# A change to a kernel

A Trainium2 kernel in raw Bass. Each change is traced through the code before it is run; then its result is given, and at the end why.

## The inputs

From the reference program:

~~~python
D_MODEL = 1024
BATCH = 1
SEQ = 512
DEPTH = 1
HEAD_DIM = D_MODEL // 16
RET_HEADS = 8
NSA_HEADS = 8
NSA_KV_GROUPS = 2
HEADS_PER_GROUP = NSA_HEADS // NSA_KV_GROUPS
RET_WIDTH = RET_HEADS * HEAD_DIM
NSA_WIDTH = NSA_HEADS * HEAD_DIM
MIX_WIDTH = RET_WIDTH + NSA_WIDTH
KV_WIDTH = NSA_KV_GROUPS * HEAD_DIM
RET_CHUNK = 128
RET_ROPE_BASE = 10000.0
NSA_ROPE_BASE = 500000.0
ROPE_DIM = HEAD_DIM // 4
CMP_BLOCK = 32
CMP_STRIDE = 16
CMP_HIDDEN = 256
SLC_BLOCK = 64
SLC_TOPK = 16
WINDOW = 512
NSA_QBLK = 64
NEG = -1e30
BIG = 1e9
EPS = 1e-6
SPLITS = (RET_WIDTH, RET_WIDTH, RET_WIDTH, RET_WIDTH, NSA_WIDTH, 6 * KV_WIDTH, 3 * NSA_HEADS, NSA_WIDTH)
PROJ_WIDTH = sum(SPLITS)
MEM_LEN = 256
CONV_CH = 512
CONV_GROUPS = 8
CONV_WIDTH = 3
MOBA_HEADS = 8
MOBA_HEAD_DIM = 64
MOBA_WIDTH = MOBA_HEADS * MOBA_HEAD_DIM
MOBA_BLOCK = 256
MOBA_TOPK = 3
MOBA_QCHUNK = 16
MEM_HEADS = 4
MEM_HEAD_DIM = 128
MEM_WIDTH = MEM_HEADS * MEM_HEAD_DIM
N_BRANCH = 3
IN_COLS = sum(IN_SPLITS)
def setup_inputs(seed=0):
    out = dict(first_inputs(seed))
    for name, value in second_inputs(seed + 1).items():
        if name != "x":
            out[name + "_2"] = value
    return out
def setup_inputs(seed=0):
    import zlib
    import numpy as np
    out = dict(_drawn_inputs(seed))
    spreads = {}
    factors = {'g_post': 2.691,
     'cmp_pe_k': 8.0,
     'cmp_pe_v': 6.545,
     'g_mix_2': 3.185,
     'b_gate_2': 8.0,
     'conv_b_2': 26.444,
     'moba_q_gain_2': 32.975,
     'moba_k_gain_2': 32.206,
     'g_mem_2': 8.0,
     'memq_gain_2': 8.0,
     'memk_gain_2': 8.0,
     'g_ffn_2': 16.209,
     'ffn_conv_b_2': 22.848}
    for name, (base, spread) in spreads.items():
        noise = np.random.default_rng([zlib.crc32(name.encode()), seed]).standard_normal(out[name].shape)
        drawn = base * np.exp(spread * noise) if base else spread * noise
        out[name] = __import__('jax').numpy.asarray(drawn.astype(out[name].dtype))
    for name, factor in factors.items():
        out[name] = (out[name] * factor).astype(out[name].dtype)
    return out
~~~

## The kernel

This version passes the check below. Parts that the changes do not touch are left out, as marked.

~~~python
from contextlib import ExitStack
import numpy as np
import concourse.bass as bass
from concourse import mybir
ALU = mybir.AluOpType
ACT = mybir.ActivationFunctionType
F32 = mybir.dt.float32
F32R = mybir.dt.float32r
BF16 = mybir.dt.bfloat16
I32 = mybir.dt.int32
AX_X = mybir.AxisListType.X
P = 128
S = 512
D = 1024
NT = S // P
H = 8
DH = 64
MEM = 256
MH, MDH = 4, 128
KT = D // P
NCMP = 31
DFF = 2816
EPS = 1e-6
NEG = -1e30
TWO_PI_A = 6.28125
TWO_PI_B = float(np.float32(np.float16(2 * np.pi - TWO_PI_A)))
TWO_PI_C = float(2 * np.pi - TWO_PI_A - TWO_PI_B)
ROUND = 12582912.0
NF_RET, NF_NSA = 32, 8
NF = NF_RET + NF_NSA
C_INV, C_VSC, C_XI, C_TRI = 0, NF, NF + 8, NF + 16
C_ID = C_TRI + P
C_DEC = C_ID + P
C_CMPB = C_DEC + 4
C_ROW = C_CMPB + NT * 32
CST = C_ROW + NT
N_CONST, N_PARAM = 5, 2
COLS = (("b_ada", 24), ("g_pre", 8), ("g_post", 8), ("b_gate", 24), ("conv_w", 12), ("conv_b", 4), ("gq", 1),
        ("gk", 1), ("gmq", 1), ("gmk", 1), ("ffw", 88), ("cpe", 32), ("ca", 8), ("cb", 8), ("cg", 8), ("eps", 1),
        ("epsg", 1))
N_COLS = sum(n for _, n in COLS[:12])
def columns(a):
    tile = lambda v: v.reshape(-1, P).T
    pair = lambda v: np.tile(v, 2)[:, None]
    parts = [tile(a["b_ada"][0]), tile(a["g_pre"][0]), tile(a["g_post"][0]), tile(a["b_gate_2"]),
             tile(a["conv_w_2"].reshape(-1)), tile(a["conv_b_2"]), pair(a["moba_q_gain_2"]),
             pair(a["moba_k_gain_2"]), a["memq_gain_2"][:, None], a["memk_gain_2"][:, None],
             tile(a["ffn_conv_w_2"].reshape(-1)), tile(a["ffn_conv_b_2"]), tile(a["cmp_pe_k"].reshape(-1)),
             tile(a["cmp_pe_v"].reshape(-1))]
    return np.ascontiguousarray(np.concatenate(parts, axis=1))
# ... lines 51 to 76 left out
FFN_GROUPS = [4, 4, 4, 4, 4, 2]
class Plan:
    def __init__(self):
        self.beats, self.steps, self.units, self.src = [], [], [], []
    def panel(self, name, form, cols, srcs, tiles=4, base=0, n=512, **more):
        first = len(self.beats)
        for i, s in enumerate(srcs):
            self.units.append(s)
            for j in range(tiles):
                self.beats.append(dict(name=name, form=form, u=len(self.units) - 1, j=j, n=n,
                                       first=i == 0, last=i == len(srcs) - 1,
                                       kts=[(base[i] + q, q) for q in range(4)], steps=[], mid=[],
                                       unit_first=j == 0, bank=j, **more))
        return first
    def step(self, start, mid=False, **s):
        s["k"] = len(self.steps)
        self.steps.append(s)
        self.beats[start]["mid" if mid else "steps"].append(s["k"])
        return s["k"]
def segments(family):
    for a in range(0, H, 4):
        for e in range(2):
            for h in (a + e, a + e + 2):
                yield [(h, 3, 0)]
                yield [(h, 0, 0), (h, 2, P)]
            yield [(a + e, 1, 0), (a + e + 2, 1, 2 * P)]
def make_plan():
    pl = Plan()
    step, beats = pl.step, pl.beats
    b0 = {}
    for name, c0, n in PANELS1:
        b0[name] = pl.panel(name, "A", c0, [("w_in", 512 * i, c0, n) for i in range(2)], base=[0, 4], n=n)
    for j in range(NT):
        step(b0["N1"] + 4 + j, kind="tr", to="n1", j=j, nb=4, beat=b0["N1"] + 4 + j)
    for c in range(2):
        step(b0["N2"] + c, kind="gp", c=c)
    step(b0["N2"] + 2, kind="nop")
    for j in range(NT):
        step(b0["N2"] + 4 + j, kind="tr", to="n2", j=j, nb=2, beat=b0["N2"] + 4 + j)
    step(b0["NQ"], kind="nop")
    pl.cmv = step(b0["NQ"] + 1, kind="cmv")
    step(b0["NQ"] + 2, kind="hid")
    step(b0["NQ"] + 3, kind="kct")
    for j in range(NT):
        step(b0["NQ"] + 4 + j, kind="tr", to="nq", j=j, nb=4, beat=b0["NQ"] + 4 + j)
    step(b0["RQ"], kind="gates")
    todo = [dict(kind="cmp", j=t) for t in range(NT)]
    for br in range(2):
        todo += [dict(kind="sm", fam="nsa", br=br, segs=s) for s in segments("nsa")]
    at = b0["RQ"] + 1
    while at < b0["NG"] + 3:
        b = beats[at]
        if todo:
            step(at, mid=True, **todo.pop(0))
        if not b["last"] and todo:
            step(at, **todo.pop(0))
        if b["name"] in ("RQ", "RK") and b["last"]:
            step(at, kind="tr", to=b["name"].lower(), j=b["j"], nb=4, beat=at)
        at += 1
    while todo:
        step(b0["NG"] + 3, **todo.pop(0))
    step(b0["NG"] + 3, kind="nop")
    step(b0["NG"] + 3, kind="nop")
    ret = [dict(kind="ret", j=n, half=h) for n in range(NT) for h in range(2)]
    at = b0["NG"] + 4
    for n in range(NT):
        for h in range(2):
            step(at, kind="ret", j=n, half=h)
            if beats[at]["name"] == "NG":
                step(at, kind="trh", src="att", j=at - b0["NG"] - 4, kt=12, beat=at)
            at += 1
        if n:
            step(at - 1, kind="gn", j=n - 1)
    step(at, kind="nop")
    step(at, kind="gn", j=3)
    for j in range(NT):
        step(b0["RG"] + 4 + j, kind="trh", src="ret", j=j, kt=8, beat=b0["RG"] + 4 + j)
    wo = [pl.panel("WO", "A", c, [("w_out", 512 * i, 512 * c, 512) for i in (1, 0)], base=[12, 8], c=c)
          for c in range(2)]
    step(wo[0], mid=True, kind="nop")
    step(wo[0] + 1, kind="mnorm", j=0)
    step(wo[0] + 2, kind="mnorm", j=1)
    for i in range(2):
        for half in range(2):
            step(wo[0] + 3 + i, mid=half == 0, kind="trh", src="mem", j=i, half=half, kt=4 * half)
    step(wo[0] + 5, kind="nop")
    mk = pl.panel("MK", "A", 0, [("w_mem", 512 * i, 0, 512) for i in range(2)], tiles=2, base=[0, 4])
    mv = pl.panel("MV", "A", 1, [("w_mem", 512 * i, 512, 512) for i in range(2)], tiles=2, base=[0, 4])
    w4 = wo[1] + 4
    def j1(j):
        return dict(kind="j1", j=j, beat=w4 + j)
    def j2(j):
        return dict(kind="j2", j=j, which=0)
    def th(j, half):
        return dict(kind="trh", src="x", j=j, half=half, kt=8 + 4 * half)
    for at, mid, s in ((w4, 0, j1(0)), (w4 + 1, 0, j1(1)), (w4 + 2, 1, j2(0)), (w4 + 2, 0, j1(2)),
                       (w4 + 3, 1, j2(1)), (w4 + 3, 0, j1(3)), (mk, 1, th(0, 0)), (mk, 0, th(0, 1)),
                       (mk + 1, 1, j2(2)), (mk + 1, 0, th(1, 0)), (mk + 2, 1, th(1, 1)), (mk + 2, 0, j2(3)),
                       (mk + 3, 1, th(2, 0)), (mk + 3, 0, th(2, 1)), (mv, 1, th(3, 0)), (mv, 0, th(3, 1))):
        step(at, mid=bool(mid), **s)
    for j in range(2):
        step(mv + 1 + j, mid=True, kind="qn", src="MK", j=j, nh=MH, beat=mk + 2 + j)
        step(mv + 1 + j, kind="tr", to="mk", j=j, nb=4, beat=mk + 2 + j)
    step(mv + 3, kind="nop")
    e0 = {}
    for name, form, c0 in PANELS2:
        e0[name] = pl.panel(name, form, c0, [("w_in_2", 512 * i, c0, 512) for i in range(2)], base=[8, 12])
    for name in ("Q", "K", "QM"):
        for j in range(NT):
            b = e0[name] + 4 + j
            step(b, kind="qn", src=name, j=j, nh=MH if name == "QM" else H, beat=b)
            step(b, kind="tr", to=name, j=j, nb=4, beat=b)
        step(b + 1, kind="nop")
    branches = [("conv", 0, 0), ("mem", 2, 4), ("moba", 1, 0)]
    g0 = {}
    for i, (name, gi, base) in enumerate(branches):
        for c in range(2):
            col = GATE0 + D * gi + 512 * c
            g0[name, c] = pl.panel("G", "B", col, [("w_in_2", 512 * q, col, 512) for q in range(2)],
                                   base=[8, 12], gi=gi, c=c)
            pl.panel("B", "B", c, [("w_br_" + name, 0, 512 * c, 512)], base=[base], i=i, c=c)
    todo = []
    for t in range(NT):
        todo += [dict(kind="sm", fam="mem", segs=[(2 * a, t, 0), (2 * a + 1, t, MEM)]) for a in range(2)]
        todo += [dict(kind="nop"), dict(kind="trh", src="ymem", j=t, kt=4)]
    todo += [dict(kind="sm", fam="moba", segs=s) for s in segments("moba")]
    todo += [dict(kind="nop")] * 2
    todo += [dict(kind="trh", src="ymoba", j=t, kt=0) for t in range(NT)] + [dict(kind="nop")]
    at = e0["CC"] + 1
    while len(todo) > 5:
        step(at, **todo.pop(0))
        if beats[at]["name"] == "CC" or todo[0]["kind"] == "nop":
            step(at, **todo.pop(0))
        at += 1
    assert at < g0["conv", 0] + 8
    at = g0["mem", 0]
    while todo:
        step(at, **todo.pop(0))
        at += 1
    w2 = [pl.panel("WY", "A", c, [("w_o", 512 * i, 512 * c, 512) for i in range(2)], base=[4, 8], c=c)
          for c in range(2)]
    w4 = w2[1] + 4
    for j in range(NT):
        step(w4 + j, kind="j2", j=j, which=1, beat=w4 + j)
        if j:
            for half in range(2):
                step(w4 + min(j + 1, 3), kind="trh", src="x2", j=j - 1, half=half, kt=12 if half == 0 else 0)
    for half in range(2):
        step(w4 + 3, kind="trh", src="x2", j=3, half=half, kt=12 if half == 0 else 0)
    step(w4 + 3, kind="nop")
    def up(g):
        act, ch, n = (4, 8)[g % 2], sum(FFN_GROUPS[:g]), FFN_GROUPS[g] * P
        if FFN_GROUPS[g] == 4:
            for name, c0 in (("UA", 0), ("UB", DFF)):
                pl.panel(name, "B", 0, [("w_up", 512 * i, c0 + ch * P, n) for i in range(2)], base=[12, 0], ch=ch,
                         act=act)
        else:
            f = pl.panel("UX", "B", 0, [("w_up2", 512 * i, ch * P, n) for i in range(2)], base=[12, 0], ch=ch,
                         act=act, packed=True)
            for b in beats[f:]:
                b["name"] = "UA" if b["j"] < 2 else "UB"
    def down(g):
        act, ch = (4, 8)[g % 2], sum(FFN_GROUPS[:g]) * P
        if FFN_GROUPS[g] == 4:
            for c in range(2):
                pl.panel("DN", "A", c, [("w_down", ch, 512 * c, 512)], base=[act], c=c, final=False)
        else:
            pl.units.append(("w_down2", ch, 0, 0))
            for c in range(2):
                for j in range(NT):
                    beats.append(dict(name="DN", form="A", u=len(pl.units) - 1, j=j, n=512, first=True, last=True,
                                      kts=[(act + q, 2 * q + c) for q in range(2)], steps=[], mid=[], bank=j,
                                      unit_first=c == 0 and j == 0, c=c, final=True))
# ... lines 250 to 257 left out
def has(s, phase):
    kind = s["kind"]
    return phase in {
        "nop": (), "tr": ("turn", "take"), "gp": ("turn", "take"), "trh": ("turn", "take"), "cmv": ("rows",),
        "hid": ("scores", "probs", "turn", "take"), "kct": ("turn", "take"), "gates": ("probs",),
        "cmp": ("scores", "rows", "probs", "turn", "take", "values", "out"),
        "sm": ("scores", "rows", "probs", "turn", "take", "values", "out"),
        "ret": ("scores", "rows", "turn", "take", "values", "out") if s.get("j") != 3 else
        ("scores", "rows", "values", "out"),
        "gn": ("rows", "probs"), "mnorm": ("probs", "take"), "j1": ("probs", "take"), "j2": ("probs", "take"),
        "qn": ("rows", "probs", "take"),
    }[kind]
def finish_plan(pl):
    pl.count = {}
    for phase in ("scores", "rows", "probs", "turn", "values", "out"):
        n, at = 0, []
# ... lines 274 to 276 left out
        pl.count[phase] = at
    for who in ("act", "dve"):
        n, at = 0, []
# ... lines 280 to 283 left out
    n, at = 0, []
# ... lines 285 to 299 left out
    pl.unit_end = {}
    for b in pl.beats:
        pl.unit_end[b["u"]] = b["b"]
    last = {}
# ... lines 304 to 313 left out
    pl.src_of_beat = {}
    pl.src_mem = {}
# ... lines 316 to 332 left out
def kib(arena, a, n):
    return arena[:, a * 256:(a + n) * 256]
def build(nc, t_in, out):
    pl = make_plan()
    beats, steps, units, count = pl.beats, pl.steps, pl.units, pl.count
    NU = len(units)
    with ExitStack() as ctx:
        def sb(name, shape, dt=F32):
            return ctx.enter_context(nc.sbuf_tensor(name, shape, dt))
        def ps(name):
            return ctx.enter_context(nc.psum_tensor(name, [P, 512], F32))
        def sem(name):
            return ctx.enter_context(nc.semaphore(name))
        raw = sb("raw", [P, 2, 2048])
        w_hi = sb("w_hi", [P, 2, 4, 512], F32R)
        w_lo = sb("w_lo", [P, 2, 4, 512], F32R)
# ... lines 349 to 356 left out
        gp = sb("gp", [P, D])
# ... lines 358 to 364 left out
        def view(start, size, pat=None, **kw):
            v = kib(arena, start, size)
            return v.rearrange(pat, **kw) if pat else v
# ... lines 368 to 386 left out
        src = view(64, 4, "p (s n) -> p s n", s=2)
# ... lines 388 to 414 left out
        x1_dram = nc.dram_tensor("x1_scratch", [S, D], F32).ap()
        CI = {}
        at = 0
# ... lines 418 to 460 left out
        hi_ready = sem("hi_ready")
        lo_ready = sem("lo_ready")
# ... lines 463 to 485 left out
        def wait_beat(eng, b):
            eng.wait_ge(beat_done, b + 1)
        def wait_evac(eng, b):
            if beats[b]["evac"] == "act":
                eng.wait_ge(evac_act, beats[b]["evac_n"])
            else:
                eng.wait_ge(evac_dve, beats[b]["evac_n"])
        def wait_taken(eng, k):
            if steps[k]["kind"] == "sm":
                eng.wait_ge(taken_act, count["take_act"][k])
            else:
                eng.wait_ge(taken_dve, count["take_dve"][k])
        def wait_probs_slot(eng, k):
            if k < 2:
                return
            s = steps[k - 2]
            if s["kind"] == "ret":
                eng.wait_ge(values_ready, count["values"][k - 2])
            elif s["kind"] in ("sm", "cmp", "hid"):
                eng.wait_ge(turned, count["turn"][k - 2])
        def wait_region(eng, kt, upto):
            for b in reversed(beats[:upto + 1]):
                if any(a == kt for a, _ in b["kts"]):
                    wait_beat(eng, b["b"])
                    return
# ... lines 511 to 527 left out
        def wait_activations(pe, b):
            if b["b"] < NT:
                pe.wait_ge(h_taken, 2 * b["j"] + 2)
            for kind in ("step", "beat"):
                found = [w[2] for a, _ in b["kts"] for w in writers.get(a, []) if w[0] < b["b"] and w[1] == kind and
                         (kind == "beat" or b["form"] == "B" or w[3] == b["j"])]
                if found and max(found) > waited.get(kind, -1):
                    waited[kind] = max(found)
                    if kind == "step":
                        wait_taken(pe, max(found))
                    else:
                        wait_evac(pe, max(found))
        DVE_TAB, DVE_RMS, DVE_X = 1, 2, 3
# ... lines 541 to 545 left out
        with nc.Block() as block:
            @block.sync
            def _(sp):
                n = 0
                which = consts_in
                def load(dst, s):
                    nonlocal n
                    n += 16
                    sp.dma_start(dst, s).then_inc(which, 16)
                load(cst[:], t_in["cst"])
                load(posi[:, 0:4], t_in["positions"].rearrange("a (t p) -> p (a t)", p=P))
                load(cols[:, 0:N_COLS], t_in["cols"])
                for g in range(2):
                    load(posi[32 * g:32 * g + NCMP, 4:5],
                         t_in["positions"][0, 31:512].rearrange("(n s) -> n s", s=1)[0:481:16])
                sp.dma_start(crow, t_in["c"].broadcast_to([P, D])).then_inc(crow_in, 16)
                sp.dma_start(x0, t_in["x"].rearrange("a (t p) d -> p (a t) d", p=P)).then_inc(x_in, 16)
                ada = t_in["ada_t"].rearrange("(c m p) k -> p c m k", m=2, p=P)
                def load_ada(i):
                    sp.dma_start(ada_t[:, ada_slot[i]], ada[:, i]).then_inc(ada_in[ada_slot[i]], 16)
                for i in range(8):
                    if i >= 4:
                        sp.wait_ge(ada_used, i - 3)
                    if i == 6:
                        sp.dma_start(raw[:, 0], t_in["weights"][0]).then_inc(raw_in[0], 16)
                    load_ada(i)
                sp.dma_start(raw[:, 1], t_in["weights"][1]).then_inc(raw_in[1], 16)
                for i in range(8, 12):
                    if i == 11:
                        sp.wait_ge(ada_used, 8)
                    load_ada(i)
                assert n == 16 * N_CONST
                which = params_in
                for v, kv in enumerate("kv"):
                    load(w2s[:, v], t_in["cmp_w2_" + kv].rearrange("a (m p) n -> p (a m) n", p=P))
                assert n == 16 * (N_CONST + N_PARAM)
                wst = t_in["weights"]
                with sp.Fori(1, NU // 2) as i:
                    for s in range(2):
                        sp.wait_ge(lo_ready, i * 2 - 1 + s)
                        sp.dma_start(raw[:, s], wst[bass.ds(i * 2 + s, 1)].rearrange("a p n -> p (a n)")).then_inc(
                            raw_in[s], 16)
                if NU % 2:
                    sp.wait_ge(lo_ready, NU - 2)
                    sp.dma_start(raw[:, 0], wst[NU - 1]).then_inc(raw_in[0], 16)
                for j in range(NT):
                    b = [b for b in beats if b["name"] == "DN" and b["final"] and b["c"] == 1 and b["j"] == j][0]
                    wait_evac(sp, b["b"])
                    sp.dma_start(out.rearrange("a (t p) d -> p (a t) d", p=P)[:, j], x2[:, j]).then_inc(out_saved, 16)
                sp.wait_ge(out_saved, 16 * NT)
            @block.gpsimd
            def _(pool):
                def low(s, n):
                    pool.wait_ge(hi_ready, n)
                    nc.gpsimd.tensor_tensor(w_lo[:, s].rearrange("p k n -> p (k n)"), raw[:, s],
                                            w_hi[:, s].rearrange("p k n -> p (k n)").bitcast(F32),
                                            ALU.subtract).then_inc(lo_ready, 1)
                low(0, 1)
                for n in range(2 * NT):
                    j, half = divmod(n, 2)
                    pool.wait_ge(stage_high, n + 1)
                    kt, q = slice(4 * half, 4 * half + 4), slice(P * j, P * j + P)
                    nc.gpsimd.tensor_tensor(a_lo[:, kt, q], stage[:, n % 4], a_hi[:, kt, q].bitcast(F32),
                                            ALU.subtract).then_inc(h_taken, 1)
                low(1, 2)
                with pool.Fori(1, NU // 2) as i:
                    for s in range(2):
                        low(s, i * 2 + 1 + s)
                if NU % 2:
                    low(0, NU)
            @block.tensor
            def _(pe):
                for n in range(2 * NT):
                    j, half = divmod(n, 2)
                    pe.wait_ge(ready_act, j + 3)
                    for q in range(4):
                        mm = pe.transpose(xbank[n][:, P * q:P * q + P],
                                          x0[:, j, 512 * half + P * q:512 * half + P * q + P], ident)
                    mm.then_inc(ready_pe, 1)
                def projection(b):
                    if b["unit_first"]:
                        pe.wait_ge(lo_ready, b["u"] + 1)
                    if b["first"]:
                        if b["bank_prev"] is not None:
                            wait_evac(pe, b["bank_prev"])
                    wait_activations(pe, b)
                    s = b["u"] % 2
                    n = b["n"]
                    dst = pj[b["bank"]][:, 0:n] if b["form"] == "A" else pj[b["bank"]][:]
                    last = len(b["kts"]) - 1
                    for i, (a, q) in enumerate(b["kts"]):
                        if i == (last + 1) // 2:
                            for k in b["mid"]:
                                step(k)
                        if b["form"] == "A":
                            st = (a_hi[:, a, P * b["j"]:P * b["j"] + P], a_lo[:, a, P * b["j"]:P * b["j"] + P])
                            mv = (w_hi[:, s, q, 0:n], w_lo[:, s, q, 0:n])
                        else:
                            st = (w_hi[:, s, q, P * b["j"]:P * b["j"] + P], w_lo[:, s, q, P * b["j"]:P * b["j"] + P])
                            mv = (a_hi[:, a], a_lo[:, a])
                        for z, (x, y) in enumerate(((0, 0), (0, 1), (1, 0))):
                            mm = pe.matmul(dst, st[x], mv[y], start=b["first"] and i == 0 and z == 0,
                                           stop=b["last"] and i == last and z == 2)
                    mm.then_inc(beat_done, 1)
                bank_user = {}
                def wait_score_bank(k):
                    p = bank_user.get(k % 2)
                    if p is not None:
                        if steps[p]["kind"] == "trh":
                            wait_taken(pe, p)
                        elif has(steps[p], "probs"):
                            pe.wait_ge(probs_ready, count["probs"][p])
                        else:
                            pe.wait_ge(rows_ready, count["rows"][p])
                    else:
                        pe.wait_ge(h_taken, 2 * NT)
                    bank_user[k % 2] = k
                def heads(s, h):
                    if s["fam"] == "mem":
                        return (slice(0, P), qmT[:, h], kmT[:, h], vm[:, :, MDH * h:MDH * h + MDH])
                    p = slice(DH * (h % 2), DH * (h % 2) + DH)
                    if s["fam"] == "moba":
                        return p, qT[:, h // 2], kT[:, h // 2], vmo[:, :, DH * h:DH * h + DH]
                    g = h // 4
                    v = (vsel, vwin)[s["br"]]
                    return p, nqT[:, h // 2], ncT[:, 2 * s["br"] + g], v[:, :, DH * g:DH * g + DH]
                def ready_inputs(k):
                    s = steps[k]
                    to = {"nsa": "nq", "mem": "QM", "moba": "QM"}.get(s.get("fam")) or {"cmp": "nq", "ret": "rk"}[
                        s["kind"]]
                    wait_taken(pe, max(p for p in range(k) if steps[p].get("to") == to))
                    names = {"sm": {"nsa": "NQ", "moba": "V", "mem": "MV"}.get(s.get("fam")), "ret": "RV",
                             "cmp": "NQ"}.get(s["kind"])
                    bb = [b for b in beats if b["name"] == names and b["last"]][-1]
                    wait_evac(pe, bb["b"])
# ... lines 681 to 718 left out
                def turn(k):
# ... lines 720 to 725 left out
                    else:
                        for p in range(k - 1, -1, -1):
                            if has(steps[p], "turn") and steps[p]["kind"] != "trh":
                                wait_taken(pe, p)
                                break
                    if kind == "gp":
                        pe.wait_ge(ready_dve, DVE_X)
                        for q in range(4):
                            mm = pe.matmul(pt[:, P * q:P * q + P], gate[:, 4 * s["c"] + q], ident, start=True,
                                           stop=True)
                    elif kind == "tr":
                        if steps[k - 1]["kind"] == "qn":
                            wait_taken(pe, k - 1)
                        wait_evac(pe, s["beat"])
                        t = rk[:, s["j"]] if s["to"] == "rk" else src[:, s["slot"]]
                        for q in range(s["nb"]):
                            mm = pe.transpose(pt[:, P * q:P * q + P], t[:, P * q:P * q + P], ident)
                    elif kind == "trh":
                        t = {"att": lambda: att[:, s["j"]], "ret": lambda: rk[:, s["j"]],
                             "mem": lambda: memr[:, s["j"], 512 * s["half"]:],
                             "x": lambda: xn[:, s["j"] % 2, 512 * s["half"]:],
                             "x2": lambda: xn[:, s["j"] % 2, 512 * s["half"]:],
                             "ymem": lambda: src[:, s["slot"]], "ymoba": lambda: ymo[:, s["j"]]}[s["src"]]()
                        if s["src"] in ("att", "ret"):
                            wait_evac(pe, s["beat"])
                        elif s["src"] in ("mem", "x", "x2"):
                            p = max(p for p in range(k) if steps[p]["kind"] in ("mnorm", "j2") and
# ... lines 753 to 792 left out
                def values(k):
# ... lines 794 to 802 left out
                    if s["kind"] == "ret":
                        pe.wait_ge(rows_ready, count["rows"][k])
                        if s["j"]:
                            wait_taken(pe, max(p for p in range(k) if steps[p]["kind"] == "ret" and
                                               steps[p]["half"] == s["half"]))
                        e = DH * s["half"]
# ... lines 809 to 832 left out
                def step(k):
                    scores(k)
                    if k >= 2:
                        values(k - 2)
                    if k >= 1:
                        turn(k - 1)
# ... lines 839 to 843 left out
            def _(act):
                marks = {}
                def link(ins):
                    marks["c"] = marks.get("c", 0) + 1
                    ins.then_inc(chain_act, 1)
                    act.wait_ge(chain_act, marks["c"])
                def done(ins, s, key):
                    marks[key] = marks.get(key, 0) + 1
                    ins.then_inc(s, 1)
                    act.wait_ge(s, marks[key])
                A = nc.scalar.activation
                def high(u):
                    act.wait_ge(raw_in[u % 2], 16 * (u // 2 + 1))
                    if u >= 2:
                        wait_beat(act, pl.unit_end[u - 2])
                    done(A(w_hi[:, u % 2].rearrange("p k n -> p (k n)"), raw[:, u % 2], ACT.Copy), hi_ready, "hi")
                act.wait_ge(crow_in, 16)
                done(A(crow, crow, ACT.Silu), ready_act, "r")
                act.wait_ge(ready_dve, DVE_TAB)
                link(A(rope_s[:], rope_s[:], ACT.Sin))
                link(A(rope_c[:], rope_c[:], ACT.Sin))
                act.wait_ge(x_in, 16)
# ... lines 866 to 870 left out
                for j in range(NT):
                    done(A(x0[:, j], x0[:, j], ACT.Copy, scale=rr[:, j:j + 1]), ready_act, "r")
                high(0)
                for n in range(2 * NT):
                    j, half = divmod(n, 2)
                    act.wait_ge(stage_ready, n + 1)
                    done(A(a_hi[:, 4 * half:4 * half + 4, P * j:P * j + P], stage[:, n % 4], ACT.Copy),
                         stage_high, "sh")
                high(1)
                def probs(k):
                    s = steps[k]
                    if not has(s, "probs"):
                        return
                    kind = s["kind"]
                    if kind == "sm":
                        act.wait_ge(rows_ready, count["rows"][k])
                        wait_probs_slot(act, k)
                        for i, (h, t, o) in enumerate(s["segs"]):
                            n = MEM if s["fam"] == "mem" else P * (t + 1)
                            ins = A(prob[:, k % 2, o:o + n], sc[k % 2][:, o:o + n], ACT.Exp,
                                    bias=nmax[:, k % 4, i:i + 1], accum_out=rsum[:, k % 4, i:i + 1])
                            if i < len(s["segs"]) - 1:
                                link(ins)
                        done(ins, probs_ready, "p")
                    elif kind == "cmp":
                        act.wait_ge(rows_ready, count["rows"][k])
                        done(A(prob[:, k % 2, 0:256], prob[:, k % 2, 0:256], ACT.Exp), probs_ready, "p")
                    elif kind == "hid":
                        act.wait_ge(scores_ready, count["scores"][k])
                        link(A(probT[:, k % 2, 0:128], sc[k % 2][:, 0:128], ACT.Silu))
                        hv = prob[:, k % 2].rearrange("p (m g r n) -> p m g r n", m=2, g=2, r=4)
                        sv = sc[k % 2][:, 128:256].rearrange("p (m g n) -> p m g n", m=2, g=2)
                        link(A(hv[:, 0], sv[:, 0].unsqueeze(2).broadcast_to([P, 2, 4, 32]), ACT.Silu))
                        done(A(hv[:, 1], sv[:, 1].unsqueeze(2).broadcast_to([P, 2, 4, 32]), ACT.Silu),
                             probs_ready, "p")
                    elif kind == "gates":
                        wait_evac(act, max(b["b"] for b in beats if b["name"] == "N2"))
                        done(A(glog[:], glog[:], ACT.Tanh, scale=0.5), probs_ready, "p")
                    elif kind == "gn":
                        act.wait_ge(rows_ready, count["rows"][k])
                        done(A(gvar[:, s["j"]], gvar[:, s["j"]], ACT.Sqrt, bias=CI["epsg"], scale=1.0 / DH),
                             probs_ready, "p")
                    elif kind in ("mnorm", "j1", "j2"):
                        if kind == "mnorm":
                            act.wait_ge(mem_in, 16)
                            t = memr[:, s["j"]]
                        elif kind == "j1":
                            wait_evac(act, s["beat"])
                            t = yo[:, s["j"]]
                        elif s["which"] == 0:
                            wait_taken(act, max(p for p in range(k) if steps[p]["kind"] == "j1" and
                                                steps[p]["j"] == s["j"]))
                            t = x1[:, s["j"]]
                        else:
                            wait_evac(act, s["beat"])
                            t = x2[:, s["j"]]
                        rms = norm[:, s["norm"]:s["norm"] + 1]
                        link(A(dump, t, ACT.Square, accum_out=rms))
                        done(A(rms, rms, ACT.Sqrt, bias=CI["eps"], scale=1.0 / D),
                             probs_ready, "p")
                    elif kind == "qn":
                        act.wait_ge(rows_ready, count["rows"][k])
                        n, w = s["nh"], S // s["nh"]
                        done(A(qsd[:, s["slot"], 0:n], qss[:, s["slot"], 0:n], ACT.Sqrt, bias=CI["eps"],
                               scale=1.0 / w), probs_ready, "p")
                def take(k):
                    s = steps[k]
                    if s["kind"] not in ("sm", "trh"):
                        return
                    act.wait_ge(turned, count["turn"][k])
                    if s["kind"] == "trh":
                        wait_region(act, s["kt"], s["in_beat"] - s["mid"])
                        done(A(a_hi[:, s["kt"]:s["kt"] + 4, P * s["j"]:P * s["j"] + P],
                               sc[k % 2][:].rearrange("p (b n) -> p b n", b=4), ACT.Copy), high_taken, "h")
                        return
                    done(A(probT[:, k % 2], pt[:], ACT.Copy), taken_act, "t")
                def step(k):
                    probs(k)
                    if k >= 1:
                        take(k - 1)
                        s = steps[k - 1]
                        if s["kind"] == "tr" and s["to"] == "n1" and s["j"] == NT - 1:
                            wait_taken(act, k - 1)
                            for l in range(2):
                                for g in range(2):
                                    act.dma_start(cblk[DH * l:DH * l + DH, :, g, 0:S - l],
                                                  kvT[DH * g:DH * g + DH, :, l:S]).then_inc(gather_in, 16)
                last_nsa = max(s["k"] for s in steps if s.get("fam") == "nsa")
                for b in beats:
# ... lines 960 to 1026 left out
                    if name == "WO" and b["last"] and b["c"] == 0 and b["j"] == 0:
                        wait_evac(act, max(q["b"] for q in beats if q["name"] == "RG"))
                        act.dma_start(x1, t_in["x"].rearrange("a (t p) d -> p (a t) d", p=P)).then_inc(xres_in, 16)
                    if name == "MV" and b["last"] and b["j"] == 1:
# ... lines 1031 to 1038 left out
            def _(dve):
                V = nc.vector
                marks = {}
                def link(ins):
                    marks["c"] = marks.get("c", 0) + 1
                    ins.then_inc(chain_dve, 1)
                    dve.wait_ge(chain_dve, marks["c"])
                def done(ins, s, key):
                    marks[key] = marks.get(key, 0) + 1
                    ins.then_inc(s, 1)
                    dve.wait_ge(s, marks[key])
                def split(kt, q, value, s, key):
                    link(V.tensor_copy(a_hi[:, kt, q], value))
                    done(V.tensor_tensor(a_lo[:, kt, q], value, a_hi[:, kt, q].bitcast(F32), ALU.subtract), s, key)
# ... lines 1053 to 1075 left out
                def adaln(i):
                    s = ada_slot[i]
                    dve.wait_ge(ada_in[s], 16 * ada_slot[:i + 1].count(s))
                    for m in range(2):
                        col = CI[("cb", "ca", "cg")[i // 4]][:, 2 * (i % 4) + m:2 * (i % 4) + m + 1]
                        ins = V.tensor_tensor_reduce(out=ada_t[:, s, m], in0=ada_t[:, s, m], in1=crow,
                                                     scale=1.0, scalar=0.0, op0=ALU.mult, op1=ALU.add,
                                                     accum_out=col)
                        if m == 0:
                            link(ins)
                    done(ins, ada_used, "ada")
# ... lines 1087 to 1113 left out
                done(V.memset(vbd.rearrange("p g r n -> p (g r n)"), 0.0), ready_dve, "r")
                def rotate(dst, s, nh, w, half, c, sn, scale_first=None):
                    a = s[:, :, 0:2 * half].rearrange("p h (t f) -> p h t f", t=2)
                    n = nh * 2 * half
                    np_ = s.shape[0]
                    bc = c.unsqueeze(1).unsqueeze(1).broadcast_to([np_, nh, 2, half])
                    bs = sn.unsqueeze(1).unsqueeze(1).broadcast_to([np_, nh, 2, half])
                    tc_ = tmp[0:np_, 0, 0:n].rearrange("p (h t f) -> p h t f", h=nh, t=2)
                    ts_ = tmp[0:np_, 1, 0:n].rearrange("p (h t f) -> p h t f", h=nh, t=2)
                    link(V.tensor_tensor(tc_, a, bc, ALU.mult))
                    link(V.tensor_tensor(ts_, a, bs, ALU.mult))
                    link(V.tensor_tensor(dst[:, :, 0:half], tc_[:, :, 0], ts_[:, :, 1], ALU.subtract))
                    return V.tensor_tensor(dst[:, :, half:2 * half], ts_[:, :, 0], tc_[:, :, 1], ALU.add)
                def h3(ap, w):
                    return ap.rearrange("p (h d) -> p h d", d=w)
                def src_slot(b):
                    s = pl.src_of_beat[b["b"]]
                    if s["slot_prev"] is not None:
                        dve.wait_ge(turned, count["turn"][s["slot_prev"]])
                    return src[:, s["slot"]], s["slot"]
# ... lines 1134 to 1140 left out
                    def e(ins):
                        done(ins, evac_dve, "e")
# ... lines 1143 to 1236 left out
                def rows(k):
# ... lines 1238 to 1278 left out
                    elif kind == "qn":
                        wait_evac(dve, s["beat"])
                        done(V.reduce_sum(qss[:, s["slot"], 0:s["nh"]], h3(tmp[:, s["slot"]], S // s["nh"]),
                                          axis=AX_X), rows_ready, "s")
# ... lines 1283 to 1334 left out
                def take(k):
# ... lines 1336 to 1339 left out
                    def f(ins):
                        done(ins, taken_dve, "t")
# ... lines 1342 to 1357 left out
                            f(V.tensor_copy({"nq": nqT, "rq": rqT, "rk": rkT}[to][:, :, q], p4))
# ... lines 1359 to 1366 left out
                    elif kind == "trh":
                        kt = slice(s["kt"], s["kt"] + 4)
                        dve.wait_ge(high_taken, count["high"][k])
                        f(V.tensor_tensor(a_lo[:, kt, q], sc[k % 2][:].rearrange("p (b n) -> p b n", b=4),
                                          a_hi[:, kt, q].bitcast(F32), ALU.subtract))
# ... lines 1372 to 1431 left out
                def step(k):
                    rows(k)
                    if k >= 2:
                        outputs(k - 2)
                    if k >= 1:
                        take(k - 1)
# ... lines 1438 to 1443 left out
def pack(unit, w):
    name, r, c, n = unit
    u = np.zeros((P, 4, 512), np.float32)
    if name == "w_up2":
        for i, c0 in enumerate((c, DFF + c)):
            u[:, :, n * i:n * i + n] = w["w_up"][r:r + 512, c0:c0 + n].reshape(4, P, n).transpose(1, 0, 2)
    elif name == "w_down2":
        u[:] = w["w_down"][r:r + 2 * P].reshape(2, P, 2, 512).transpose(1, 0, 2, 3).reshape(P, 4, 512)
    else:
        u[:, :, 0:n] = w[name][r:r + 512, c:c + n].reshape(4, P, n).transpose(1, 0, 2)
    return u.reshape(P, 2048)
_INS = ["x", "c", "positions", "cmp_w1_k", "cmp_w2_k", "cmp_w1_v", "cmp_w2_v", "mem_2", "g_mem_2",
        "g_mix_2", "g_ffn_2"]
def kernel(**inputs):
# ... lines 1458 to 1471 left out
    for name, v in arrays.items():
        named[f"in_{name}"] = v
        t_in[name] = nc.dram_tensor(f"in_{name}", v.shape, mybir.dt.from_np(v.dtype), kind="ExternalInput").ap()
    out = nc.dram_tensor("out", (1, S, D), F32, kind="ExternalOutput").ap()
# ... lines 1476 to 1480 left out
~~~

## The check

Each version is built for the chip and then run in the instruction-level simulator with its race detector on. The run must end, and the outputs must be finite and agree with the reference within bounds. A version can fail by a data race, a semaphore race, a deadlock, NaN or inf, wrong values, a read of memory that it has not written, or a refusal by the build. The simulator fills memory that was never written with NaN and refuses most reads of bytes that still belong to an earlier tile.

## Change 1, to the kernel above

~~~diff
--- before.py
+++ after.py
@@ -100,44 +100,51 @@
                 yield [(h, 3, 0)]
                 yield [(h, 0, 0), (h, 2, P)]
             yield [(a + e, 1, 0), (a + e + 2, 1, 2 * P)]
+def spread(pl, todo, b, mid, last, last_mid, also=()):
+    places = []
+    while (b, -mid) <= (last, -last_mid):
+        places.append((b, mid))
+        b, mid = (b, 0) if mid else (b + 1, 1)
+    n = 0
+    for i, place in enumerate(places):
+        while n < len(todo) and n * len(places) // len(todo) <= i:
+            pl.step(place[0], mid=bool(place[1]), **todo[n])
+            n += 1
+        if place in also:
+            pl.step(place[0], mid=bool(place[1]), **also[place])
 def make_plan():
     pl = Plan()
     step, beats = pl.step, pl.beats
     b0 = {}
     for name, c0, n in PANELS1:
         b0[name] = pl.panel(name, "A", c0, [("w_in", 512 * i, c0, n) for i in range(2)], base=[0, 4], n=n)
-    for j in range(NT):
-        step(b0["N1"] + 4 + j, kind="tr", to="n1", j=j, nb=4, beat=b0["N1"] + 4 + j)
+    def turns(name, to, nb):
+        for j in range(NT):
+            b = b0[name] + 4 + j
+            step(b + 1, mid=True, kind="tr", to=to, j=j, nb=nb, beat=b)
+    turns("N1", "n1", 4)
+    step(b0["N2"] + 1, mid=True, kind="nop")
     for c in range(2):
-        step(b0["N2"] + c, kind="gp", c=c)
-    step(b0["N2"] + 2, kind="nop")
-    for j in range(NT):
-        step(b0["N2"] + 4 + j, kind="tr", to="n2", j=j, nb=2, beat=b0["N2"] + 4 + j)
-    step(b0["NQ"], kind="nop")
+        step(b0["N2"] + 2, mid=c == 0, kind="gp", c=c)
+    step(b0["N2"] + 3, kind="nop")
+    turns("N2", "n2", 2)
+    step(b0["NQ"] + 1, mid=True, kind="nop")
     pl.cmv = step(b0["NQ"] + 1, kind="cmv")
     step(b0["NQ"] + 2, kind="hid")
     step(b0["NQ"] + 3, kind="kct")
-    for j in range(NT):
-        step(b0["NQ"] + 4 + j, kind="tr", to="nq", j=j, nb=4, beat=b0["NQ"] + 4 + j)
+    turns("NQ", "nq", 4)
     step(b0["RQ"], kind="gates")
     todo = [dict(kind="cmp", j=t) for t in range(NT)]
     for br in range(2):
         todo += [dict(kind="sm", fam="nsa", br=br, segs=s) for s in segments("nsa")]
-    at = b0["RQ"] + 1
-    while at < b0["NG"] + 3:
-        b = beats[at]
-        if todo:
-            step(at, mid=True, **todo.pop(0))
-        if not b["last"] and todo:
-            step(at, **todo.pop(0))
-        if b["name"] in ("RQ", "RK") and b["last"]:
-            step(at, kind="tr", to=b["name"].lower(), j=b["j"], nb=4, beat=at)
-        at += 1
-    while todo:
-        step(b0["NG"] + 3, **todo.pop(0))
+    also = {}
+    for name in ("RQ", "RK"):
+        for j in range(NT):
+            b = b0[name] + 4 + j
+            also[b + 1, 1] = dict(kind="tr", to=name.lower(), j=j, nb=4, beat=b)
+    spread(pl, todo, b0["RQ"] + 1, 1, b0["NG"] + 2, 0, also)
+    step(b0["NG"] + 3, mid=True, kind="nop")
     step(b0["NG"] + 3, kind="nop")
-    step(b0["NG"] + 3, kind="nop")
-    ret = [dict(kind="ret", j=n, half=h) for n in range(NT) for h in range(2)]
     at = b0["NG"] + 4
     for n in range(NT):
         for h in range(2):
@@ -149,17 +156,17 @@
             step(at - 1, kind="gn", j=n - 1)
     step(at, kind="nop")
     step(at, kind="gn", j=3)
-    for j in range(NT):
-        step(b0["RG"] + 4 + j, kind="trh", src="ret", j=j, kt=8, beat=b0["RG"] + 4 + j)
     wo = [pl.panel("WO", "A", c, [("w_out", 512 * i, 512 * c, 512) for i in (1, 0)], base=[12, 8], c=c)
           for c in range(2)]
-    step(wo[0], mid=True, kind="nop")
-    step(wo[0] + 1, kind="mnorm", j=0)
-    step(wo[0] + 2, kind="mnorm", j=1)
+    for j in range(NT):
+        step(wo[0] + j, mid=True, kind="trh", src="ret", j=j, kt=8, beat=b0["RG"] + 4 + j)
+    step(wo[0] + 4, mid=True, kind="nop")
+    for j in range(2):
+        step(wo[0] + 5 + j, kind="mnorm", j=j)
     for i in range(2):
         for half in range(2):
-            step(wo[0] + 3 + i, mid=half == 0, kind="trh", src="mem", j=i, half=half, kt=4 * half)
-    step(wo[0] + 5, kind="nop")
+            step(wo[0] + 8 + i, mid=half == 0, kind="trh", src="mem", j=i, half=half, kt=4 * half)
+    step(wo[0] + 10, mid=True, kind="nop")
     mk = pl.panel("MK", "A", 0, [("w_mem", 512 * i, 0, 512) for i in range(2)], tiles=2, base=[0, 4])
     mv = pl.panel("MV", "A", 1, [("w_mem", 512 * i, 512, 512) for i in range(2)], tiles=2, base=[0, 4])
     w4 = wo[1] + 4
@@ -182,11 +189,13 @@
     for name, form, c0 in PANELS2:
         e0[name] = pl.panel(name, form, c0, [("w_in_2", 512 * i, c0, 512) for i in range(2)], base=[8, 12])
     for name in ("Q", "K", "QM"):
-        for j in range(NT):
+        for j in range(NT + 1):
             b = e0[name] + 4 + j
-            step(b, kind="qn", src=name, j=j, nh=MH if name == "QM" else H, beat=b)
-            step(b, kind="tr", to=name, j=j, nb=4, beat=b)
-        step(b + 1, kind="nop")
+            if j < NT:
+                step(b, kind="qn", src=name, j=j, nh=MH if name == "QM" else H, beat=b)
+            if j:
+                step(b, kind="tr", to=name, j=j - 1, nb=4, beat=b - 1)
+                step(b + 1, mid=True, kind="nop")
     branches = [("conv", 0, 0), ("mem", 2, 4), ("moba", 1, 0)]
     g0 = {}
     for i, (name, gi, base) in enumerate(branches):
@@ -201,13 +210,9 @@
         todo += [dict(kind="nop"), dict(kind="trh", src="ymem", j=t, kt=4)]
     todo += [dict(kind="sm", fam="moba", segs=s) for s in segments("moba")]
     todo += [dict(kind="nop")] * 2
-    todo += [dict(kind="trh", src="ymoba", j=t, kt=0) for t in range(NT)] + [dict(kind="nop")]
-    at = e0["CC"] + 1
-    while len(todo) > 5:
-        step(at, **todo.pop(0))
-        if beats[at]["name"] == "CC" or todo[0]["kind"] == "nop":
-            step(at, **todo.pop(0))
-        at += 1
+    at = g0["conv", 0] + 6
+    spread(pl, todo, e0["CC"] + 1, 0, at, 0)
+    todo = [dict(kind="trh", src="ymoba", j=t, kt=0) for t in range(NT)] + [dict(kind="nop")]
     assert at < g0["conv", 0] + 8
     at = g0["mem", 0]
     while todo:
@@ -582,11 +587,11 @@
                 wst = t_in["weights"]
                 with sp.Fori(1, NU // 2) as i:
                     for s in range(2):
-                        sp.wait_ge(lo_ready, i * 2 - 1 + s)
+                        sp.wait_ge(lo_ready, i * 4 - 2 + 2 * s)
                         sp.dma_start(raw[:, s], wst[bass.ds(i * 2 + s, 1)].rearrange("a p n -> p (a n)")).then_inc(
                             raw_in[s], 16)
                 if NU % 2:
-                    sp.wait_ge(lo_ready, NU - 2)
+                    sp.wait_ge(lo_ready, 2 * NU - 4)
                     sp.dma_start(raw[:, 0], wst[NU - 1]).then_inc(raw_in[0], 16)
                 for j in range(NT):
                     b = [b for b in beats if b["name"] == "DN" and b["final"] and b["c"] == 1 and b["j"] == j][0]
@@ -596,23 +601,26 @@
             @block.gpsimd
             def _(pool):
                 def low(s, n):
-                    pool.wait_ge(hi_ready, n)
-                    nc.gpsimd.tensor_tensor(w_lo[:, s].rearrange("p k n -> p (k n)"), raw[:, s],
-                                            w_hi[:, s].rearrange("p k n -> p (k n)").bitcast(F32),
-                                            ALU.subtract).then_inc(lo_ready, 1)
-                low(0, 1)
+                    for half in range(2):
+                        pool.wait_ge(hi_ready, n + half - 1)
+                        z = slice(2 * half, 2 * half + 2)
+                        nc.gpsimd.tensor_tensor(w_lo[:, s, z].rearrange("p k n -> p (k n)"),
+                                                raw[:, s, 1024 * half:1024 * half + 1024],
+                                                w_hi[:, s, z].rearrange("p k n -> p (k n)").bitcast(F32),
+                                                ALU.subtract).then_inc(lo_ready, 1)
+                low(0, 2)
                 for n in range(2 * NT):
                     j, half = divmod(n, 2)
                     pool.wait_ge(stage_high, n + 1)
                     kt, q = slice(4 * half, 4 * half + 4), slice(P * j, P * j + P)
                     nc.gpsimd.tensor_tensor(a_lo[:, kt, q], stage[:, n % 4], a_hi[:, kt, q].bitcast(F32),
                                             ALU.subtract).then_inc(h_taken, 1)
-                low(1, 2)
+                low(1, 4)
                 with pool.Fori(1, NU // 2) as i:
                     for s in range(2):
-                        low(s, i * 2 + 1 + s)
+                        low(s, i * 4 + 2 + 2 * s)
                 if NU % 2:
-                    low(0, NU)
+                    low(0, 2 * NU)
             @block.tensor
             def _(pe):
                 for n in range(2 * NT):
@@ -624,7 +632,7 @@
                     mm.then_inc(ready_pe, 1)
                 def projection(b):
                     if b["unit_first"]:
-                        pe.wait_ge(lo_ready, b["u"] + 1)
+                        pe.wait_ge(lo_ready, 2 * b["u"] + 1)
                     if b["first"]:
                         if b["bank_prev"] is not None:
                             wait_evac(pe, b["bank_prev"])
@@ -637,6 +645,8 @@
                         if i == (last + 1) // 2:
                             for k in b["mid"]:
                                 step(k)
+                        if b["unit_first"] and q == 2:
+                            pe.wait_ge(lo_ready, 2 * b["u"] + 2)
                         if b["form"] == "A":
                             st = (a_hi[:, a, P * b["j"]:P * b["j"] + P], a_lo[:, a, P * b["j"]:P * b["j"] + P])
                             mv = (w_hi[:, s, q, 0:n], w_lo[:, s, q, 0:n])
@@ -734,8 +744,9 @@
                             mm = pe.matmul(pt[:, P * q:P * q + P], gate[:, 4 * s["c"] + q], ident, start=True,
                                            stop=True)
                     elif kind == "tr":
-                        if steps[k - 1]["kind"] == "qn":
-                            wait_taken(pe, k - 1)
+                        for p in range(k - 1, k - 4, -1):
+                            if steps[p]["kind"] == "qn" and steps[p]["beat"] == s["beat"]:
+                                wait_taken(pe, p)
                         wait_evac(pe, s["beat"])
                         t = rk[:, s["j"]] if s["to"] == "rk" else src[:, s["slot"]]
                         for q in range(s["nb"]):
@@ -856,7 +867,9 @@
                     act.wait_ge(raw_in[u % 2], 16 * (u // 2 + 1))
                     if u >= 2:
                         wait_beat(act, pl.unit_end[u - 2])
-                    done(A(w_hi[:, u % 2].rearrange("p k n -> p (k n)"), raw[:, u % 2], ACT.Copy), hi_ready, "hi")
+                    for half in range(2):
+                        done(A(w_hi[:, u % 2, 2 * half:2 * half + 2].rearrange("p k n -> p (k n)"),
+                               raw[:, u % 2, 1024 * half:1024 * half + 1024], ACT.Copy), hi_ready, "hi")
                 act.wait_ge(crow_in, 16)
                 done(A(crow, crow, ACT.Silu), ready_act, "r")
                 act.wait_ge(ready_dve, DVE_TAB)
@@ -876,7 +889,8 @@
                     act.wait_ge(stage_ready, n + 1)
                     done(A(a_hi[:, 4 * half:4 * half + 4, P * j:P * j + P], stage[:, n % 4], ACT.Copy),
                          stage_high, "sh")
-                high(1)
+                    if n == 4:
+                        high(1)
                 def probs(k):
                     s = steps[k]
                     if not has(s, "probs"):
~~~

### Trace

1. Hunks in order.
- `spread` added; `make_plan` moves `tr` steps to the mid of the next beat (`src`, `pt`), the NSA steps onto spread places, `trh` "ret" to `wo[0]+0..3` mid (`a_hi/a_lo` kt 8..11), and `mnorm` and `trh` "mem" later.
- Q/K/QM: order becomes `qn_j`, `tr_{j-1}`, `nop`.
- mem/moba steps go through `spread`, from CC+1 to `g0["conv",0]+6`.
- SP: `lo_ready` thresholds doubled.
- Pool `low`: two halves, each waiting `hi_ready` and incrementing `lo_ready`.
- PE `projection`: waits `2u+1`, then `2u+2` at `q == 2`.
- PE `turn`: looks back three steps for the matching `qn`.
- ACT `high`: two halves; `high(1)` moves after `n == 4`.

2. Weight counts. ACT raises `hi_ready` to 2u+1 and 2u+2 for unit u. `low(s, n)` waits `n + half - 1`. For u=0, n=2: waits 1, 2. For u=1, n=4: waits 3, 4. In the loop, i=1, s=0 is u=2 with n=6: waits 5, 6. For i=10, s=1, u=21, n=44: waits 43, 44 = 2u+1, 2u+2. The odd tail u=NU-1, n=2NU: waits 2NU-1, 2NU. Each half therefore reads a `w_hi` half already written.

3. SP reload of `raw` for u=2i+s needs both lows of u-2, so `lo_ready` 2(u-1) = 4i-2+2s, which is the printed value. i=1 gives 2 and 4; the tail needs 2(NU-2) = 2NU-4. ACT's reads of `raw` precede those lows through `hi_ready`.

4. Can PE read an unwritten half? Half z covers k-tiles 2z, 2z+1, that is floats 1024z onward, matching `w_lo[:, s, z]`. On `unit_first`, q=0,1 follow 2u+1 and q=2 follows 2u+2. In the packed DN unit, `kts` for c=0 use q = 0, 2, so the second wait still occurs before q=2. The c=1 beats use q = 1, 3 but come later in PE order. Beats with j>0 inherit both waits. Writing `w_hi` for u waits `wait_beat(act, pl.unit_end[u - 2])`, which implies PE passed both low waits of u-2, so Pool has finished reading `w_hi` too. `w_lo` for u follows `hi_ready` for u, hence the same beat. Operands stay SBUF only, legal for Pool.

5. Does moving `high(1)` block? It waits `raw_in[1]` at 16. SP issues that load after `load_ada(7)`, which needs `ada_used` 4. Stage n=1 is the upper half (kt 4..7), whose scales would need the adaLN chunks up to 7; the DVE lines for stage are not printed. What is printed is that ACT has already met `stage_ready` 5. `adaln` itself waits only on `ada_in` and, through `crow`, on early ACT work, so no printed wait leads back to `high(1)`. Pool takes stages 0..7 before `low(1, 4)` and needs no `hi_ready` 3 until then, so no cycle shows.

6. `turns`. N1 steps at mid of N1+5..N1+8; PE runs `turn(k - 1)` inside the next step, so tr0 turns at mid of N1+6. `src` has two slots, so evacuation of N1+6 waits on that turn, and that evacuation needs `beat_done` of N1+6, issued after the mid. No cycle. The last one turns at the N2+1 mid `nop`; ACT waits its take in that same step and then starts the gather, while DVE's `take(k - 1)` is in its same step. The step numbers remain in beat order: N2+1 mid, N2+2 mid, N2+2, N2+3, N2+5 mid onward, NQ+1 mid, NQ+1.

7. `spread` for NSA. `segments` gives 20, twice, plus 4 cmp: 44. PANELS1 is left out; if RQ, RK, RV precede NG there are 52 places: n=0 gives 0, n=5 gives 5, n=6 gives 7, n=43 gives 50, all placed. The cmp steps still directly precede the first sm. RQ's tr0 is at RQ+5 mid and another `also` step stands at RQ+6 mid, so its turn happens before RQ+6 is done even if a place is empty. The two nops at NG+3 give the last sm its values and outputs at k+2, before `ret`.

8. The `qn` look-back. Number the Q steps: qn0=0, qn1=1, tr0=2, nop=3, qn2=4, tr1=5, nop=6, qn3=7, tr2=8, nop=9, tr3=10, nop=11. `range(k - 1, k - 4, -1)` visits k-1, k-2, k-3. tr0 finds qn0 at k-2; tr3 finds qn3 at k-3. But tr1 (5) visits 4, 3, 2 and misses qn1 at 1; tr2 (8) misses qn2 at 4. Does PE then transpose a row that DVE has not normalised?

9. The preceding branch in `turn` finds the previous non-`trh` turn and runs `wait_taken(pe, p)`. For tr1 that is tr0. DVE's `take` of qn1 runs in step 2, the take of tr0 in step 3, both through `done(ins, taken_dve, "t")` on one counter, and `done` waits each completion. So tr0's count implies qn1's take. For tr2, tr1's take (step 6) follows qn2's (step 5). The missed match is closed transitively. The first `tr` steps with negative p index the last steps, kinds `nop` and `trh`, so the `qn` test fails before `["beat"]` is read.

10. Slots in that order. Evacuation of Q+6 reuses slot 0 and waits tr0's turn, which occurs at mid of Q+6: no cycle. `rows(qn1)` reduces `tmp` in DVE step 1 before `take(qn0)` runs there, so even a take that used `tmp` as scratch would not spoil it. How `slot` is assigned to a `qn` lies in the left-out `finish_plan` lines; that cannot be settled here.

11. `trh` "ret". Steps at wo0+0..3 mid turn at wo0+1..4 mid. Beats wo0+0..3 read kt 12..15; kt 8 is first read at wo0+4, j=0, needing only row block 0, taken around wo0+1. j=3 reads at wo0+7, after the take in the wo0+4 `nop`. `wait_activations` filters on `w[3] == b["j"]` and waits it. The mem tiles (kt 0..7) turn by wo0+10, and MK starts at wo0+16. `mnorm` precedes its `trh` by two beats. Where `memr` and `yo` lie against `rk`, and where the mem load is issued, is left out.

12. Mem/moba: same step sequence, 38 steps, then the `ymoba` turns at `g0["mem",0]`, after the conv B panels that read kt 0..3. The QM closing `nop` at QM+9 mid fits before CC+1 if CC follows QM.

13. Weighing. No printed line yields a fault. The riskiest new access is PE's transpose for tr1 and tr2, closed by the wait on the previous turn's take. The residual risk is an overlay of `rk` by a load during WO, or the slot assignment, both unseen. The forecast is that it will pass.

Verdict before the run: it passes the check (chance of passing: 73 in 100).

### Result

The version passed the check.

## Why change 1 passed

A near version failed with a data race:

~~~text
RaceCondition: Single-core race (core 0)
READ(w_hi) without proper synchronization with prior op WRITE(w_hi) which is Activation instruction #589, but this READ is only synchronized with Activation instructions through #588.
Prior Instruction I-8791 : ACT Activation wait:S[hi_ready]>=185 out=[dt.float32r@w_hi_set+1024:[[4096, 128], [1, 1024]]] in=[dt.float32@raw_set+1024:[[4096, 128], [1, 1024]], 0, 1, 0] func=ActivationFunctionType.Copy  update:S[hi_ready]++1
[cut]
~~~

From that version to this one:

~~~diff
--- before.py
+++ after.py
@@ -646,5 +646,5 @@
                             for k in b["mid"]:
                                 step(k)
-                        if b["unit_first"] and i == 2:
+                        if b["unit_first"] and q == 2:
                             pe.wait_ge(lo_ready, 2 * b["u"] + 2)
                         if b["form"] == "A":
~~~

The delicate place is PE's second weight wait. `low` releases a unit's halves separately, and PE needs the upper one before k-tile q = 2.

Most units have four `kts`, so i and q coincide there. The final `w_down2` beats carry `kts=[(act + q, 2 * q + c) for q in range(2)]`: two entries, q = 0 and 2 for c = 0. `unit_first` holds only for c = 0, j = 0.

There `i == 2` never occurs, so the near version skips the wait for `2 * b["u"] + 2` in that unit. `q == 2` is met at i = 1 and keeps it.

The message fits. The unordered write is `w_hi_set+1024`, the upper half of slot 0. Its `hi_ready` wait of 185 is 2u + 1 with u = 92, an even unit, and its own increment makes 186. That unit is likely `w_down2`; the message names neither it nor PE as reader. The first matmul at q = 2 reads `w_hi`, as reported.

The rule comes from the code's counts and from the Trainium skill's architecture page: engines run in parallel and are ordered only by semaphores.

On a chip. No chip run of this version is shown, and a pass in the simulator leaves that open.

The trace in hindsight. The forecast was right. Step 4 decided it: "kts for c=0 use q = 0, 2, so the second wait still occurs before q=2" is exactly what the near version lacks.

Step 11 is false: "`mnorm` precedes its `trh` by two beats". The steps stand at `wo[0] + 5 + j` and `wo[0] + 8 + i`, three beats apart; nothing hangs on it.

Step 13 ranked tr1 and tr2 as riskiest, though the run pair points to step 4's line.

Step 9's `else` follows an unprinted condition. Steps 5, 7, 10, 11 and 12 lean on left-out stage, panel-order, slot or overlay lines. The pass settles those doubts for the simulated run only.

To carry over. When one readiness wait is split into halves of a weight tile, key the second wait to the index that selects the half, and test it on the unit whose k-tile list is shortest or strided.
